# A change to a kernel

A Trainium2 kernel in raw Bass. Each change is traced through the code before it is run; then its result is given, and at the end why.

## The inputs

From the reference program:

~~~python
D_MODEL = 1024
BATCH = 1
SEQ = 256
DEPTH = 2
D_MIX = D_MODEL
MLSTM_HEADS = 4
MLSTM_DQK = D_MODEL // 8
MLSTM_DV = D_MODEL // 8
MLSTM_WIDTH = MLSTM_HEADS * MLSTM_DV
CONV_WIDTH = D_MIX - MLSTM_WIDTH
CONV_K = 3
CHUNK = 64
N_GROUPS = 4
EXPERTS_PER_GROUP = 4
TOP_K = 2
D_EXPERT = D_MODEL // 2
ALPHA = (2 * DEPTH) ** 0.25
BETA = (8 * DEPTH) ** -0.25
LN_EPS = 1e-5
IN_SIZES = (MLSTM_HEADS * MLSTM_DQK, MLSTM_HEADS * MLSTM_DQK, MLSTM_WIDTH, MLSTM_WIDTH,
            MLSTM_HEADS, MLSTM_HEADS, CONV_WIDTH, CONV_WIDTH, CONV_WIDTH)
D_IN = sum(IN_SIZES)
kernel_name = 'hybrid_mlstm_shortconv_hiermoe_deepnorm_adaln'
_drawn_inputs = setup_inputs
def setup_inputs(seed: int = 0) -> dict:
    key = jax.random.key(seed)
    ks = jax.random.split(key, 24)
    nrm = jax.random.normal
    H = MLSTM_HEADS
    G, E, F = N_GROUPS, EXPERTS_PER_GROUP, D_EXPERT
    x = nrm(ks[0], (BATCH, SEQ, D_MODEL), jnp.float32)
    c = nrm(ks[1], (BATCH, D_MODEL), jnp.float32)
    w_ada = nrm(ks[2], (DEPTH, D_MODEL, 6 * D_MODEL)) * (0.2 * D_MODEL ** -0.5)
    b_ada = 0.02 * nrm(ks[3], (DEPTH, 6 * D_MODEL))
    w_in = nrm(ks[4], (DEPTH, D_MODEL, D_IN)) * D_MODEL ** -0.5
    b_i = 0.1 * nrm(ks[5], (DEPTH, H))
    b_f = jnp.linspace(3.0, 6.0, H)[None, :] + 0.1 * nrm(ks[6], (DEPTH, H))
    b_gates = jnp.concatenate([b_i, b_f], axis=-1)
    mh_norm_w = 1.0 + 0.02 * nrm(ks[7], (DEPTH, MLSTM_WIDTH))
    w_conv = nrm(ks[8], (DEPTH, CONV_K, CONV_WIDTH)) * CONV_K ** -0.5
    w_out = nrm(ks[9], (DEPTH, D_MIX, D_MODEL)) * (BETA * D_MIX ** -0.5)
    ln1_g = 1.0 + 0.02 * nrm(ks[10], (DEPTH, D_MODEL))
    ln1_b = 0.02 * nrm(ks[11], (DEPTH, D_MODEL))
    w_grp = nrm(ks[12], (DEPTH, D_MODEL, G)) * D_MODEL ** -0.5
    b_grp = 0.01 * nrm(ks[13], (DEPTH, G))
    w_router = nrm(ks[14], (DEPTH, D_MODEL, G * E)) * D_MODEL ** -0.5
    b_router = 0.01 * nrm(ks[15], (DEPTH, G * E))
    w_gate = nrm(ks[16], (DEPTH, G, E, D_MODEL, F)) * D_MODEL ** -0.5
    w_up = nrm(ks[17], (DEPTH, G, E, D_MODEL, F)) * D_MODEL ** -0.5
    w_down = nrm(ks[18], (DEPTH, G, E, F, D_MODEL)) * (BETA * F ** -0.5)
    ln2_g = 1.0 + 0.02 * nrm(ks[19], (DEPTH, D_MODEL))
    ln2_b = 0.02 * nrm(ks[20], (DEPTH, D_MODEL))
    return {'x': x, 'c': c, 'w_ada': w_ada, 'b_ada': b_ada, 'w_in': w_in, 'b_gates': b_gates,
            'mh_norm_w': mh_norm_w, 'w_conv': w_conv, 'w_out': w_out, 'ln1_g': ln1_g,
            'ln1_b': ln1_b, 'w_grp': w_grp, 'b_grp': b_grp, 'w_router': w_router,
            'b_router': b_router, 'w_gate': w_gate, 'w_up': w_up, 'w_down': w_down,
            'ln2_g': ln2_g, 'ln2_b': ln2_b}
def setup_inputs(seed=0):
    import zlib
    import numpy as np
    out = dict(_drawn_inputs(seed))
    spreads = {}
    factors = {'mh_norm_w': 8.0, 'b_grp': 23.018, 'b_router': 20.486}
    for name, (base, spread) in spreads.items():
        noise = np.random.default_rng([zlib.crc32(name.encode()), seed]).standard_normal(out[name].shape)
        drawn = base * np.exp(spread * noise) if base else spread * noise
        out[name] = jnp.asarray(drawn.astype(out[name].dtype))
    for name, factor in factors.items():
        out[name] = (out[name] * factor).astype(out[name].dtype)
    return out
~~~

## The kernel

This version passes the check below. Parts that the changes do not touch are left out, as marked.

~~~python
from contextlib import ExitStack
import concourse.bass as bass
from concourse import mybir
ACT = mybir.ActivationFunctionType
ALU = mybir.AluOpType
AX = mybir.AxisListType
F32 = mybir.dt.float32
BF16 = mybir.dt.bfloat16
I32 = mybir.dt.int32
P = 128
HEADS = 4
EPS = 1e-5
CAP = 64
MASKED = -1e30
def trunk_kernel(nc, x, c, w_ada, b_ada, w_in, b_gates, mh_norm_w, w_conv, w_out, ln1_g, ln1_b,
                 w_grp, b_grp, w_router, b_router, w_gate, w_up, w_down, ln2_g, ln2_b, out):
    _, SEQ, D = x.shape
    DEPTH = w_in.shape[0]
    G, E, _, F = w_gate.shape[1:]
    T = SEQ // P
    KC = D // P
    FC = F // P
    DK = D // 8
    WM = HEADS * DK
    CH = WM // P
    EXPERTS = G * E
    PAIRS = EXPERTS // 2
    ROUNDS = SEQ // CAP
    NMOD = 6 * D // P
    ALPHA = float((2 * DEPTH) ** 0.25)
    SCALE = float(DK) ** -0.5
    assert T == 2 and DK == P and WM == 512 and 2 * CAP == P and CH == HEADS and F == 512
    RING = 6
    COLS = 512
    ADA1, PROJ, ADA2, WOUT, ADA3, ADA4, MOE = 0, 4, 11, 13, 15, 19, 21
    UNITS = MOE + 6 * PAIRS
    NBLK = 24
    COL_GATES = 4 * WM
    PROJ_COL = [0, WM, 2 * WM, 3 * WM, COL_GATES + 8 + WM, COL_GATES + 8 + 2 * WM, COL_GATES + 8]
    ADA_UNIT = [ADA1 + i for i in range(4)] + [ADA2, ADA2 + 1] + [ADA3 + i for i in range(4)] + [ADA4, ADA4 + 1]
    ctx = ExitStack()
    with ctx:
        def sb(name, shape, dt=F32):
            return ctx.enter_context(nc.sbuf_tensor(name, shape, dt))
        def sem(name):
            return ctx.enter_context(nc.semaphore(name))
        bank = [ctx.enter_context(nc.psum_tensor(f"bank{i}", [P, COLS], F32)) for i in range(8)]
        ring = [sb(f"ring{i}", [P, KC, COLS]) for i in range(RING)]
        w_gates_sb = sb("w_gates_sb", [P, DEPTH, KC, 8])
        w_route_sb = sb("w_route_sb", [P, DEPTH, KC, G + EXPERTS])
        ident = sb("ident", [P, P])
        causal = sb("causal", [P, 3 * P])
        before = sb("before", [P, P])
# ... lines 54 to 61 left out
        zeros = sb("zeros", [P, COLS], BF16)
        b_gates_col = sb("b_gates_col", [8, DEPTH])
        b_route_col = sb("b_route_col", [G + EXPERTS, DEPTH])
        b_ada_col = sb("b_ada_col", [P, DEPTH, NMOD])
        w_conv_col = sb("w_conv_col", [P, DEPTH, 3 * CH])
        cond = sb("cond", [P, KC, 32])
        mh_w = sb("mh_w", [P, WM])
# ... lines 69 to 73 left out
        X = sb("X", [P, T, D])
# ... lines 75 to 86 left out
        expo = sb("expo", [P, HEADS, 3 * P])
        b_ada_rows = expo[0:NMOD, 0, 0:DEPTH * P].rearrange("r (l p) -> r l p", l=DEPTH)
        w_conv_rows = expo[0:3 * CH, 1, 0:DEPTH * P].rearrange("r (l p) -> r l p", l=DEPTH)
        c_rows = expo[0:KC, 2, 0:P]
        cums = [sb(f"cums{i}", [8, P + SEQ]) for i in range(2)]
        maxs = [sb(f"maxs{i}", [HEADS, P + SEQ]) for i in range(2)]
        a_col = sb("a_col", [P, T, HEADS])
        exp_neg_m = sb("exp_neg_m", [P, T, HEADS])
        den = sb("den", [P, T, HEADS])
        dmax = sb("dmax", [P, T, HEADS])
        stats_h = sb("stats_h", [P, T * HEADS, 6])
        mv_h = sb("mv_h", [P, T * HEADS, 2])
        stats = sb("stats", [P, T, 2, 6])
        mv = sb("mv", [P, T, 2])
        var = sb("var", [P, 8])
        lnv = sb("lnv", [P, 8])
        rstd = sb("rstd", [P, 8])
        nt = sb("nt", [P, 8])
        tmp = sb("tmp", [P, COLS])
        logT = sb("logT", [G + EXPERTS, SEQ])
        logit = sb("logit", [P, T, G + EXPERTS])
        gmax = sb("gmax", [P, T, 1])
        grp1 = sb("grp1", [P, T, G])
        ew = sb("ew", [P, T, G, E])
        sel = sb("sel", [P, T, E])
        sel2 = sb("sel2", [P, T, E])
        top1 = sb("top1", [P, T, E])
        top2 = sb("top2", [P, T, E])
        m1 = sb("m1", [P, T, 1])
        m2 = sb("m2", [P, T, 1])
        sc = sb("sc", [P, T, E])
        scm = sb("scm", [P, T, 1])
        dif = sb("dif", [P, T, G + 1])
        dexp = sb("dexp", [P, T, G + 1])
        wsum = sb("wsum", [P, T, 3])
        both = sb("both", [P, T, E])
        wboth = sb("wboth", [P, T, E])
        comb = sb("comb", [P, T, EXPERTS])
        mask = sb("mask", [P, T, EXPERTS])
        pos = sb("pos", [P, T, EXPERTS])
        pmax = sb("pmax", [P, 1])
        pall = sb("pall", [1, 1])
        flag = sb("flag", [1, DEPTH], I32)
        disp = [ccT[:, i, :].rearrange("p (t s) -> p t s", t=T) for i in range(2)]
        dispw = [ccT[:, 2 + i, :].rearrange("p (t s) -> p t s", t=T) for i in range(2)]
        xg = qT[:, :, :].rearrange("p h s -> p (h s)").rearrange("p (k s) -> p k s", k=KC)
        dn = kT[:, :, :].rearrange("p h s -> p (h s)")
        sg, hh = o_sig[:, 0, :], o_sig[:, 1, :]
        hhT = hb[:, 0, :].rearrange("p (f s) -> p f s", f=FC)
        combT = hb[:, 1, 0:SEQ]
        landed = [sem(f"landed{i}") for i in range(RING)]
        x_landed = sem("x_landed")
        c_landed = sem("c_landed")
        cols_landed = sem("cols_landed")
        small_landed = sem("small_landed")
        route_landed = sem("route_landed")
        rows_landed = sem("rows_landed")
        consts = sem("consts")
        const_step = sem("const_step")
        dve_consts = sem("dve_consts")
        cT_ready, cond_ready, cols_ready, cols_copied = sem("cT_ready"), sem("cond_ready"), sem("cols_ready"), sem("cols_copied")
        ada_sum, ada_part, ada_ext = sem("ada_sum"), sem("ada_part"), sem("ada_ext")
        mod_ready, gate_row_ready = sem("mod_ready"), sem("gate_row_ready")
        xT_ready, uT_act, uT_dve = sem("xT_ready"), sem("uT_act"), sem("uT_dve")
        gates_ready, neg_ready, ln_ready, cum_ready = sem("gates_ready"), sem("neg_ready"), sem("ln_ready"), sem("cum_ready")
        aF_ready, rows_ready, bcast_ready = sem("aF_ready"), sem("rows_ready"), sem("bcast_ready")
        expm_ready, arg_ready, exp_ready = sem("expm_ready"), sem("arg_ready"), sem("exp_ready")
        proj_done, proj_act, proj_dve = sem("proj_done"), sem("proj_act"), sem("proj_dve")
        score_done, prob_ready, pv_done = sem("score_done"), sem("prob_ready"), sem("pv_done")
        hvar_ready, hrs_ready, h_ready, hT_done, hT_copied = sem("hvar_ready"), sem("hrs_ready"), sem("h_ready"), sem("hT_done"), sem("hT_copied")
        mix_done, var_ready, rs_ready, x_ready = sem("mix_done"), sem("var_ready"), sem("rs_ready"), sem("x_ready")
        logT_done, logT_copied, logit_done = sem("logT_done"), sem("logT_copied"), sem("logit_done")
        dif_ready, dexp_ready, mask_ready, pos_done = sem("dif_ready"), sem("dexp_ready"), sem("mask_ready"), sem("pos_done")
        pmax_ready, pmaxT_done, flag_ready = sem("pmax_ready"), sem("pmaxT_done"), sem("flag_ready")
        y_done = sem("y_done")
        dve_step, act_step = sem("dve_step"), sem("act_step")
        stored = sem("stored")
        class ExpertSems:
            def __init__(self, tag):
                self.disp = sem(f"disp_built{tag}")
                self.dispw = sem(f"dispw_built{tag}")
                self.gath = sem(f"gathered{tag}")
                self.xg_act = sem(f"xg_act{tag}")
                self.xg_dve = sem(f"xg_dve{tag}")
                self.gate = sem(f"gate_done{tag}")
                self.up = sem(f"up_done{tag}")
                self.sg = sem(f"silu_ready{tag}")
                self.hh = sem(f"hidden_ready{tag}")
                self.hT = sem(f"hiddenT_done{tag}")
                self.hTc = sem(f"hiddenT_copied{tag}")
                self.cT = sem(f"combineT_done{tag}")
                self.cTc = sem(f"combineT_copied{tag}")
                self.down = sem(f"down_done{tag}")
                self.dn_act = sem(f"down_act{tag}")
                self.dn_dve = sem(f"down_dve{tag}")
                self.added = sem(f"pair_added{tag}")
        main = ExpertSems("")
        over = [ExpertSems(f"_over{l}") for l in range(DEPTH)]
        over_landed = [[sem(f"over_landed{l}_{j}") for j in range(6)] for l in range(DEPTH)]
        wg_all = w_gate.rearrange("l g e (k h p) f -> p (l g e k) h f", p=P, h=2)
        wu_all = w_up.rearrange("l g e (k h p) f -> p (l g e k) h f", p=P, h=2)
        wd_all = w_down.rearrange("l g e (k p) n -> p (l g e k) n", p=P)
        def unit_source(l, u):
            if u in ADA_UNIT:
                w, col = w_ada, ADA_UNIT.index(u) * COLS
            elif u < ADA2:
                w, col = w_in, PROJ_COL[u - PROJ]
            else:
                w, col = w_out, (u - WOUT) * COLS
            return w[l].rearrange("(k p) n -> p k n", p=P)[:, :, col:col + COLS]
        def slot(l, u):
            return (l * UNITS + u) % RING
        def arrived(eng, l, u, more=0):
            eng.wait_ge(landed[slot(l, u)], 16 * ((l * UNITS + u) // RING + 1) + 16 * more)
        def blocks_before(u):
            return [4, 8, 10, 12, 16, 20, 24][u]
        def released(eng, l, u):
            if u in ADA_UNIT:
                eng.wait_ge(ada_sum, 12 * l + ADA_UNIT.index(u) + 1)
            elif u < ADA2:
                eng.wait_ge(proj_done, NBLK * l + blocks_before(u - PROJ))
            elif u < MOE:
                eng.wait_ge(mix_done, 4 * l + 2 * (u - WOUT) + 2)
            else:
                pair, j = divmod(u - MOE, 6)
                expert_released(eng, PAIRS * l + pair, j)
        def expert_released(eng, n, j):
            eng.wait_ge((main.gate, main.up, main.down)[j // 2], 2 * n + j % 2 + 1)
        def expert_dma(eng, l, p, j, s, signal):
            first = (l * EXPERTS + 2 * p) * 4
            rows = slice(first, first + 8) if isinstance(first, int) else bass.ds(first, 8)
            h = j % 2
            src = (wg_all, wu_all)[j // 2][:, rows, h, :] if j < 4 else wd_all[:, rows, h * COLS:(h + 1) * COLS]
            eng.dma_start(ring[s][:, :, :], src).then_inc(signal, 16)
        block = ctx.enter_context(nc.Block())
        @block.sync
        def _(sp):
            sp.dma_start(c_rows, c.rearrange("a (k p) -> (a k) p", p=P)).then_inc(c_landed, 16)
            for l in range(DEPTH):
                sp.dma_start(b_ada_rows[:, l, :], b_ada[l].rearrange("(k p) -> k p", p=P)).then_inc(cols_landed, 16)
                sp.dma_start(w_conv_rows[:, l, :], w_conv[l].rearrange("k (c p) -> (k c) p", p=P)).then_inc(cols_landed, 16)
            for t in range(T):
                sp.dma_start(X[:, t, :], x[0, t * P:(t + 1) * P, :]).then_inc(x_landed, 16)
            for l in range(DEPTH):
                for u in range(MOE):
                    if l * UNITS + u >= RING:
                        prev = (l, u - RING) if u >= RING else (l - 1, UNITS + u - RING)
                        released(sp, *prev)
                    sp.dma_start(ring[slot(l, u)][:, :, :], unit_source(l, u)).then_inc(landed[slot(l, u)], 16)
                for j in range(6):
                    released(sp, l, MOE + j - RING)
                    expert_dma(sp, l, 0, j, slot(l, MOE + j), landed[slot(l, MOE + j)])
                with sp.Fori(1, PAIRS) as p:
                    for j in range(6):
                        expert_released(sp, PAIRS * l + p - 1, j)
                        expert_dma(sp, l, p, j, slot(l, MOE + j), landed[slot(l, MOE + j)])
                sp.wait_ge(flag_ready, l + 1)
                more = sp.value_load(flag[0:1, l:l + 1])
                with sp.If(more != 0):
                    sp.wait_ge(main.down, 2 * PAIRS * (l + 1))
                    with sp.Fori(0, ROUNDS - 1) as r:
                        with sp.Fori(0, PAIRS) as p:
                            for j in range(6):
                                sp.wait_ge(over[l].down, 2 * (r * PAIRS + p))
                                expert_dma(sp, l, p, j, slot(l, MOE + j), over_landed[l][j])
                    sp.wait_ge(over[l].down, 2 * (ROUNDS - 1) * PAIRS)
            for t in range(T):
                sp.wait_ge(x_ready, 2 * T * (DEPTH - 1) + T + t + 1)
                sp.dma_start(out[0, t * P:(t + 1) * P, :], X[:, t, :]).then_inc(stored, 16)
            sp.wait_ge(stored, 16 * T)
        @block.gpsimd
        def _(pool):
            def select(t, pattern, base, cm, op, fill):
                return pool.affine_select(out=t, in_=t, compare_op=op, fill=fill, base=base,
                                          pattern=pattern, channel_multiplier=cm)
            def load_rows(l, which):
                g, b = ((ln1_g, ln1_b), (ln2_g, ln2_b))[which]
                gt = (2, 5)[which]
                pool.dma_start(gate_row[:, which, :], b_ada[l, gt * D:(gt + 1) * D].partition_broadcast(P)).then_inc(rows_landed, 16)
                pool.dma_start(ln_g[:, which, :], g[l].partition_broadcast(P)).then_inc(rows_landed, 16)
                pool.dma_start(ln_b[:, which, :], b[l].partition_broadcast(P)).then_inc(rows_landed, 16)
                if which == 0:
                    pool.dma_start(mh_w[:, :], mh_norm_w[l].partition_broadcast(P)).then_inc(rows_landed, 16)
            pool.memset(ident[:, :], 0.0).then_inc(const_step, 1)
            pool.memset(partials[:, :], 0.0).then_inc(const_step, 1)
            pool.memset(causal[:, :], 0.0).then_inc(const_step, 1)
            pool.memset(before[:, :], 1.0).then_inc(const_step, 1)
            pool.memset(ones[:, :], 1.0).then_inc(const_step, 1)
            pool.memset(pick_i[:, :], 0.0).then_inc(const_step, 1)
            pool.memset(pick_f[:, :], 0.0).then_inc(const_step, 1)
            pool.memset(pick_negf[:, :], 0.0).then_inc(const_step, 1)
            pool.memset(head_row[:, :, :], 0.0).then_inc(const_step, 1)
            pool.wait_ge(const_step, 9)
            select(ident[:, :], [[-1, P]], 0, 1, ALU.not_equal, 1.0).then_inc(const_step, 1)
            for r in range(4):
                pool.wait_ge(const_step, 10 + r)
                pool.memset(partials[32 * r:32 * r + 1, :], 1.0).then_inc(const_step, 1)
            pool.wait_ge(const_step, 14)
            select(causal[:, 0:SEQ], [[1, SEQ]], 0, -1, ALU.is_ge, MASKED).then_inc(const_step, 1)
            select(causal[:, SEQ:SEQ + P], [[1, P]], 0, -1, ALU.is_ge, MASKED).then_inc(const_step, 1)
            select(before[:, :], [[1, P]], 0, -1, ALU.is_gt, 0.0).then_inc(const_step, 1)
            select(pick_i[:, :], [[-1, HEADS]], 0, 1, ALU.not_equal, 1.0).then_inc(const_step, 1)
            select(pick_f[:, :], [[-1, HEADS]], -HEADS, 1, ALU.not_equal, 1.0).then_inc(const_step, 1)
            select(pick_negf[:, :], [[-1, HEADS]], -HEADS, 1, ALU.not_equal, -1.0).then_inc(const_step, 1)
            select(head_row[:, :, :], [[-1, HEADS], [0, P]], 0, 1, ALU.not_equal, 1.0).then_inc(const_step, 1)
            pool.iota(slots[:, :], pattern=[[1, CAP]], base=0, channel_multiplier=0,
                      allow_small_or_imprecise_dtypes=True).then_inc(const_step, 1)
            pool.iota(prefer[:, :], pattern=[[-1, G]], base=G, channel_multiplier=0,
                      allow_small_or_imprecise_dtypes=True).then_inc(const_step, 1)
            pool.wait_ge(const_step, 23)
            pool.memset(tmp[:, 0:1], 0.0).then_inc(consts, 1)
            for l in range(DEPTH):
                if l:
                    pool.wait_ge(x_ready, 2 * T * l)
                arrived(pool, l, PROJ + 1)
                load_rows(l, 0)
                load_rows(l, 1)
        @block.tensor
        def _(pe):
# ... lines 306 to 316 left out
            def ada_extract(l, i):
                pe.wait_ge(ada_part, 12 * l + i + 1)
                if i // 2 in (2, 5):
                    last = pe.matmul(bank[4 + i % 2][:, :], partials[:, :], part[:, i % 2, :], start=True, stop=True)
                else:
                    for q in range(4):
                        last = pe.matmul(bank[6][:, 4 * i + q:4 * i + q + 1], part[:, i % 2, q * P:(q + 1) * P],
                                         partials[:, 0:1], start=True, stop=True)
                last.then_inc(ada_ext, 1)
            def ada_units(l, first, n):
                for i in range(first, first + n):
                    ada_unit(l, i)
                    if i > first:
                        ada_extract(l, i - 1)
                ada_extract(l, first + n - 1)
            def transpose_x(ready, value, step):
                for t in range(T):
                    pe.wait_ge(ready, value + t * step)
                    for kc in range(KC):
                        o = (kc % 2) * SEQ + t * P
                        last = pe.transpose(bank[kc // 2][:, o:o + P], X[:, t, kc * P:(kc + 1) * P], ident[:, :])
                        if kc % 2 and t == T - 1:
                            last.then_inc(xT_ready, 1)
            def wait_block(l, b):
                if b >= 4:
                    if b - 4 < 16:
                        pe.wait_ge(proj_act, 16 * l + b - 3)
                    else:
                        pe.wait_ge(proj_dve, 8 * l + b - 19)
            def proj_channels(l, u, b0):
                arrived(pe, l, PROJ + u)
                w = ring[slot(l, PROJ + u)]
                for q in range(4):
                    wait_block(l, b0 + q)
                    for kc in range(KC):
                        last = pe.matmul(bank[4 + (b0 + q) % 4][:, 0:SEQ], w[:, kc, q * P:(q + 1) * P],
                                         uT[:, kc, :], start=(kc == 0), stop=(kc == KC - 1))
                    last.then_inc(proj_done, 1)
            def proj_tokens(l, u, b0):
                arrived(pe, l, PROJ + u)
                w = ring[slot(l, PROJ + u)]
                for t in range(T):
                    wait_block(l, b0 + t)
                    for kc in range(KC):
                        last = pe.matmul(bank[4 + (b0 + t) % 4][:, :], uT[:, kc, t * P:(t + 1) * P],
                                         w[:, kc, :], start=(kc == 0), stop=(kc == KC - 1))
                    last.then_inc(proj_done, 1)
            def gather(S, n, b):
                pe.wait_ge(S.disp, n + 1)
                for kc in range(KC):
                    for t in range(T):
                        last = pe.matmul(bank[6 + kc // 4][:, (kc % 4) * P:(kc % 4 + 1) * P],
                                         X[:, t, kc * P:(kc + 1) * P], disp[b][:, t, :],
                                         start=(t == 0), stop=(t == T - 1))
                    if kc % 4 == 3:
                        last.then_inc(S.gath, 1)
            def gate_up(bk, s, here, done):
                for h in range(2):
                    here(h)
                    for k in range(4):
                        for j in range(2):
                            last = pe.matmul(bank[bk][CAP * j:CAP * (j + 1), :], xg[:, 2 * k + h, CAP * j:CAP * (j + 1)],
                                             ring[s[h]][:, 4 * j + k, :], start=(h == 0 and k == 0),
                                             stop=(h == 1 and k == 3), tile_position=(0, CAP * j))
                    last.then_inc(done, 1)
            def hidden_T(S, n):
                pe.wait_ge(S.hh, n + 1)
                for f in range(FC):
                    last = pe.transpose(bank[6][:, f * P:(f + 1) * P], hh[:, f * P:(f + 1) * P], ident[:, :])
                last.then_inc(S.hT, 1)
            def combine_T(S, n, b):
                pe.wait_ge(S.dispw, n + 1)
                for t in range(T):
                    last = pe.transpose(bank[7][:, t * P:(t + 1) * P], dispw[b][:, t, :], ident[:, :])
                last.then_inc(S.cT, 1)
# ... lines 392 to 402 left out
                                             start=(f == 0), stop=(f == FC - 1), tile_position=(0, CAP * j))
                    last.then_inc(S.down, 1)
            def combine(S, n):
                pe.wait_ge(S.dn_act, n + 1)
                pe.wait_ge(S.dn_dve, n + 1)
                pe.wait_ge(S.cTc, n + 1)
                for t in range(T):
                    for half in range(2):
                        last = pe.matmul(bank[2 * t + half][:, :], combT[:, t * P:(t + 1) * P],
                                         dn[:, half * COLS:(half + 1) * COLS], start=False, stop=False,
                                         skip_group_check=True)
                last.then_inc(S.added, 1)
            def pair(l, p, b, first=False, final=False):
                n = PAIRS * l + p
                turn = p
                s = [slot(l, MOE + j) for j in range(6)]
                pe.wait_ge(main.xg_act, n + 1)
                pe.wait_ge(main.xg_dve, n + 1)
                gate_up(4, s[0:2], lambda i: arrived(pe, l, MOE + i, turn), main.gate)
                if first:
                    pe.wait_ge(flag_ready, l + 1)
                else:
                    combine(main, n - 1)
                gate_up(5, s[2:4], lambda i: arrived(pe, l, MOE + 2 + i, turn), main.up)
                if not final:
                    gather(main, n + 1, 1 - b)
                    pe.wait_ge(main.xg_act, n + 2)
                hidden_T(main, n)
                if not final:
                    pe.wait_ge(main.xg_dve, n + 2)
                combine_T(main, n, b)
                down(main, n, s[4:6], lambda i: arrived(pe, l, MOE + 4 + i, turn))
            pe.wait_ge(consts, 1)
            pe.wait_ge(c_landed, 16)
            pe.transpose(bank[6][:, 256:256 + KC], c_rows, ident[0:KC, 0:KC]).then_inc(cT_ready, 1)
            pe.wait_ge(cols_landed, 16 * 2 * DEPTH)
            for i in range(DEPTH):
                pe.transpose(bank[7][:, 64 * i:64 * i + NMOD], b_ada_rows[:, i, :], ident[0:NMOD, 0:NMOD])
                last = pe.transpose(bank[7][:, 128 + 16 * i:128 + 16 * i + 3 * CH], w_conv_rows[:, i, :],
                                    ident[0:3 * CH, 0:3 * CH])
            last.then_inc(cols_ready, 1)
            transpose_x(x_landed, 16 * T, 0)
            pe.wait_ge(cond_ready, 1)
            for l in range(DEPTH):
                ada_units(l, 0, 4)
                if l:
                    transpose_x(x_ready, 2 * T * l - T + 1, 1)
                pe.wait_ge(uT_act, 8 * l + 4)
                pe.wait_ge(uT_dve, 8 * l + 4)
                pe.wait_ge(small_landed, 16 * 2 * DEPTH)
                for kc in range(KC):
                    last = pe.matmul(bank[3][0:8, 0:SEQ], w_gates_sb[:, l, kc, :], uT[:, kc, :],
                                     start=(kc == 0), stop=(kc == KC - 1))
                last.then_inc(gates_ready, 1)
                proj_channels(l, 0, 0)
                pe.wait_ge(cum_ready, l + 1)
                pe.matmul(bank[2][0:HEADS, 0:SEQ], pick_i[:, :], gate_pre, start=True, stop=False)
                pe.matmul(bank[2][0:HEADS, 0:SEQ], pick_negf[:, :], cums[0][:, P:P + SEQ], start=False, stop=True)
                pe.matmul(bank[2][0:HEADS, SEQ:2 * SEQ], pick_f[:, :], cums[0][:, P:P + SEQ],
                          start=True, stop=True).then_inc(aF_ready, 1)
                proj_channels(l, 1, 4)
                pe.wait_ge(rows_ready, l + 1)
                for t in range(T):
                    pe.transpose(bank[3][:, 8 * t:8 * t + HEADS], a_row[:, t * P:(t + 1) * P], ident[0:HEADS, 0:HEADS])
                    pe.transpose(bank[2][:, 8 * t:8 * t + HEADS], neg_m[:, t * P:(t + 1) * P], ident[0:HEADS, 0:HEADS])
                for h in range(HEADS):
                    last = pe.matmul(bank[h // 2][:, (h % 2) * SEQ:(h % 2 + 1) * SEQ], head_row[:, h, :],
                                     neg_g, start=True, stop=True)
                last.then_inc(bcast_ready, 1)
                proj_tokens(l, 2, 8)
                pe.wait_ge(proj_act, 16 * l + 8)
                pe.wait_ge(arg_ready, HEADS * (l + 1))
                pe.wait_ge(expm_ready, l + 1)
                for h in range(HEADS):
                    pe.matmul(bank[h][:, 0:SEQ], kT[:, h, 0:P], qT[:, h, :], start=True, stop=True)
                    pe.matmul(bank[h][:, SEQ:SEQ + P], kT[:, h, P:SEQ], qT[:, h, P:SEQ],
                              start=True, stop=True).then_inc(score_done, 1)
                proj_tokens(l, 3, 10)
                proj_channels(l, 4, 12)
                pe.wait_ge(proj_act, 16 * l + 10)
                for h in range(HEADS):
                    pe.wait_ge(prob_ready, HEADS * l + h + 1)
                    pe.matmul(bank[h][:, 0:DK + 1], expo[:, h, 0:P], v_ext[:, 0, h, :], start=True, stop=True)
                    pe.matmul(bank[h][:, DK + 1:2 * DK + 2], expo[:, h, P:SEQ], v_ext[:, 0, h, :], start=True, stop=False)
                    pe.matmul(bank[h][:, DK + 1:2 * DK + 2], expo[:, h, SEQ:SEQ + P], v_ext[:, 1, h, :],
                              start=False, stop=True).then_inc(pv_done, 1)
                proj_channels(l, 5, 16)
                proj_channels(l, 6, 20)
                pe.wait_ge(proj_dve, 8 * l + 8)
                ada_units(l, 4, 2)
                pe.wait_ge(h_ready, l + 1)
                pe.wait_ge(gate_row_ready, 4 * l + 2)
                for h in range(HEADS):
                    for t in range(T):
                        o = (h % 2) * SEQ + t * P
                        last = pe.transpose(bank[4 + h // 2][:, o:o + P], hb[:, t, h * DK:(h + 1) * DK], ident[:, :])
                    if h % 2:
                        last.then_inc(hT_done, 1)
                pe.wait_ge(hT_copied, 2 * (l + 1))
# ... lines 502 to 512 left out
                pe.wait_ge(uT_dve, 8 * l + 8)
                pe.wait_ge(route_landed, 16 * 4 * DEPTH)
                for kc in range(KC):
                    last = pe.matmul(bank[6][0:G + EXPERTS, 0:SEQ], w_route_sb[:, l, kc, :], uT[:, kc, :],
# ... lines 517 to 545 left out
                with pe.If(more != 0):
                    S = over[l]
# ... lines 548 to 553 left out
                            pe.wait_ge(S.xg_dve, n + 1)
                            here = lambda j: pe.wait_ge(over_landed[l][j], 16 * n + 16)
                            gate_up(4, s[0:2], lambda i: here(i), S.gate)
                            gate_up(5, s[2:4], lambda i: here(2 + i), S.up)
                            hidden_T(S, n)
                            combine_T(S, n, 0)
                            down(S, n, s[4:6], lambda i: here(4 + i))
                            combine(S, n)
                pe.matmul(bank[0][:, :], zeros[:, 0:P], zeros[:, :], start=False, stop=True,
                          skip_group_check=True).then_inc(y_done, 1)
        @block.scalar
        def _(act):
            steps = [0]
            def link(ins):
                steps[0] += 1
                ins.then_inc(act_step, 1)
                act.wait_ge(act_step, steps[0])
            def ada_copies(l, first, n):
                for i in range(first, first + n):
                    act.wait_ge(ada_sum, 12 * l + i + 1)
                    if 12 * l + i >= 2:
                        act.wait_ge(ada_ext, 12 * l + i - 1)
                    act.activation(part[:, i % 2, :], bank[4 + i % 2][:, :], ACT.Copy).then_inc(ada_part, 1)
            def modulate(l, which):
                for kc in (2, 3, 6, 7):
                    act.wait_ge(xT_ready, 8 * l + 4 * which + kc // 2 + 1)
                    act.activation(uT[:, kc, :], bank[kc // 2][:, (kc % 2) * SEQ:(kc % 2 + 1) * SEQ], ACT.Identity,
                                   bias=mod[:, 2 * which, kc:kc + 1], scale=mod[:, 2 * which + 1, kc:kc + 1]).then_inc(uT_act, 1)
            def rsqrt(first, n, ready, value, done):
                act.wait_ge(ready, value)
                link(act.activation(lnv[:, first:first + n], var[:, first:first + n], ACT.Ln))
                act.activation(rstd[:, first:first + n], lnv[:, first:first + n], ACT.Exp, scale=-0.5).then_inc(done, 1)
            def ln_rsqrt(l, which, t):
                rsqrt(t, 1, var_ready, T * (2 * l + which) + t + 1, rs_ready)
            def xg_half(S, n):
                act.wait_ge(S.gath, 2 * n + 1)
                for kc in range(4):
                    last = act.activation(xg[:, kc, :], bank[6][:, kc * P:(kc + 1) * P], ACT.Identity,
                                          bias=mod[:, 2, kc:kc + 1], scale=mod[:, 3, kc:kc + 1])
                last.then_inc(S.xg_act, 1)
            def silu(S, n):
                act.wait_ge(S.gate, 2 * n + 2)
                act.wait_ge(S.hh, n)
                act.activation(sg, bank[4][:, :], ACT.Silu).then_inc(S.sg, 1)
            def copies(S, n):
                act.wait_ge(S.hT, n + 1)
                act.activation(hb[:, 0, :], bank[6][:, :], ACT.Copy).then_inc(S.hTc, 1)
                act.wait_ge(S.down, 2 * n + 1)
                act.activation(dn[:, 0:COLS], bank[6][:, :], ACT.Copy).then_inc(S.dn_act, 1)
            for l in range(DEPTH):
                act.dma_start(b_gates_col[:, l:l + 1], b_gates[l].rearrange("(k a) -> k a", a=1)).then_inc(small_landed, 16)
                act.dma_start(w_gates_sb[:, l, :, :], w_in[l].rearrange("(k p) n -> p k n", p=P)[:, :, COL_GATES:COL_GATES + 8]).then_inc(small_landed, 16)
            act.wait_ge(cT_ready, 1)
            for kc in range(KC):
                last = act.activation(cond[:, kc, :], bank[6][:, 256 + kc:257 + kc].to_broadcast([P, 32]), ACT.Silu)
            last.then_inc(cond_ready, 1)
            for l in range(DEPTH):
                done = T if l else 0
                ada_copies(l, done, 4 - done)
                if l == 0:
                    for i in range(DEPTH):
                        act.dma_start(b_route_col[0:G, i:i + 1], b_grp[i].rearrange("(k a) -> k a", a=1)).then_inc(route_landed, 16)
                        act.dma_start(b_route_col[G:G + EXPERTS, i:i + 1], b_router[i].rearrange("(k a) -> k a", a=1)).then_inc(route_landed, 16)
                        act.dma_start(w_route_sb[:, i, :, 0:G], w_grp[i].rearrange("(k p) n -> p k n", p=P)).then_inc(route_landed, 16)
                        act.dma_start(w_route_sb[:, i, :, G:G + EXPERTS], w_router[i].rearrange("(k p) n -> p k n", p=P)).then_inc(route_landed, 16)
                act.wait_ge(mod_ready, 2 * l + 1)
                modulate(l, 0)
                act.wait_ge(neg_ready, l + 1)
                link(act.activation(gate_ln, gate_neg, ACT.Exp))
                act.activation(gate_ln, gate_ln, ACT.Ln, bias=1.0).then_inc(ln_ready, 1)
                for b in range(8):
                    act.wait_ge(proj_done, NBLK * l + b + 1)
                    act.activation((qT, kT)[b // 4][:, b % 4, :], bank[4 + b % 4][:, 0:SEQ], ACT.Copy).then_inc(proj_act, 1)
                act.wait_ge(bcast_ready, l + 1)
                act.activation(exp_neg_m[:, :, :], bank[2][:, 0:16].rearrange("p (t c) -> p t c", t=T)[:, :, 0:HEADS],
                               ACT.Exp).then_inc(expm_ready, 1)
                for h in range(HEADS):
                    act.wait_ge(arg_ready, HEADS * l + h + 1)
                    act.activation(expo[:, h, :], expo[:, h, :], ACT.Exp).then_inc(exp_ready, 1)
                for t in range(T):
                    act.wait_ge(proj_done, NBLK * l + 9 + t)
                    if t == 0:
                        act.wait_ge(dve_consts, 1)
                    act.activation(v_ext[:, t, :, 0:DK], bank[4 + t][:, :].rearrange("p (h d) -> p h d", h=HEADS),
                                   ACT.Copy).then_inc(proj_act, 1)
                for t in range(T):
                    act.wait_ge(proj_done, NBLK * l + 11 + t)
                    act.activation(o_sig[:, t, :], bank[6 + t][:, :], ACT.Exp, scale=-1.0).then_inc(proj_act, 1)
                for q in range(CH):
                    act.wait_ge(proj_done, NBLK * l + 13 + q)
                    act.activation(ccT[:, q, :], bank[4 + q][:, 0:SEQ], ACT.Copy).then_inc(proj_act, 1)
                rsqrt(0, T * HEADS, hvar_ready, l + 1, hrs_ready)
                ada_copies(l, 4, 2)
                for b in range(2):
                    act.wait_ge(hT_done, 2 * l + b + 1)
                    act.activation(mixT[:, 2 * b:2 * b + 2, :], bank[4 + b][:, :].rearrange("p (h s) -> p h s", h=2),
                                   ACT.Copy).then_inc(hT_copied, 1)
                ln_rsqrt(l, 0, 0)
                ada_copies(l, 6, 2)
                ln_rsqrt(l, 0, 1)
                ada_copies(l, 8, 2)
                act.wait_ge(mod_ready, 2 * l + 2)
                modulate(l, 1)
                act.wait_ge(dif_ready, l + 1)
                act.activation(dexp[:, :, :], dif[:, :, :], ACT.Exp).then_inc(dexp_ready, 1)
                ada_copies(l, 10, 2)
                xg_half(main, PAIRS * l)
                def pair(p, final=False):
                    n = PAIRS * l + p
                    silu(main, n)
                    if not final:
                        xg_half(main, n + 1)
                    copies(main, n)
# ... lines 667 to 678 left out
                for t in range(T):
                    if l + 1 < DEPTH:
                        ada_copies(l + 1, t, 1)
                    ln_rsqrt(l, 1, t)
        @block.vector
        def _(dve):
            steps = [0]
            def link(ins):
                steps[0] += 1
                ins.then_inc(dve_step, 1)
                dve.wait_ge(dve_step, steps[0])
            def modulate(l, which):
                for kc in (0, 1, 4, 5):
                    dve.wait_ge(xT_ready, 8 * l + 4 * which + kc // 2 + 1)
                    dve.tensor_scalar(uT[:, kc, :], bank[kc // 2][:, (kc % 2) * SEQ:(kc % 2 + 1) * SEQ],
                                      mod[:, 2 * which + 1, kc:kc + 1], mod[:, 2 * which, kc:kc + 1],
                                      ALU.mult, ALU.add).then_inc(uT_dve, 1)
            def newton(first, n, ready, value):
                dve.wait_ge(ready, value)
                link(dve.tensor_tensor(nt[:, first:first + n], rstd[:, first:first + n], rstd[:, first:first + n], ALU.mult))
                link(dve.tensor_tensor(nt[:, first:first + n], nt[:, first:first + n], var[:, first:first + n], ALU.mult))
                link(dve.tensor_scalar(nt[:, first:first + n], nt[:, first:first + n], -0.5, 1.5, ALU.mult, ALU.add))
                link(dve.tensor_tensor(rstd[:, first:first + n], rstd[:, first:first + n], nt[:, first:first + n], ALU.mult))
            def gate_rows(l, which, i0):
                for half in range(2):
                    dve.wait_ge(ada_ext, 12 * l + i0 + half + 1)
                    cols = slice(half * COLS, (half + 1) * COLS)
                    dve.scalar_tensor_tensor(out=gate_row[:, which, cols], in0=bank[4 + half][:, :], scalar=1.0,
                                             in1=gate_row[:, which, cols], op0=ALU.add, op1=ALU.add).then_inc(gate_row_ready, 1)
            def shift_scale(l):
                dve.wait_ge(ada_ext, 12 * l + 10)
                dve.tensor_tensor(mod[:, 2, :], bank[6][:, 3 * KC:4 * KC], b_ada_col[:, l, 3 * KC:4 * KC], ALU.add)
                dve.scalar_tensor_tensor(out=mod[:, 3, :], in0=bank[6][:, 4 * KC:5 * KC], scalar=1.0,
                                         in1=b_ada_col[:, l, 4 * KC:5 * KC], op0=ALU.add, op1=ALU.add).then_inc(mod_ready, 1)
# ... lines 713 to 723 left out
                def moments(t):
                    link(dve.bn_aggr(mv[:, t, :], stats[:, t, :, :].rearrange("p a b -> p (a b)")))
                    dve.tensor_scalar(var[:, t:t + 1], mv[:, t, 1:2], EPS, None, ALU.add).then_inc(var_ready, 1)
                def centre(t):
                    link(dve.scalar_tensor_tensor(out=X[:, t, :], in0=X[:, t, :], scalar=mv[:, t, 0:1],
                                                  in1=ln_g[:, which, :], op0=ALU.subtract, op1=ALU.mult))
                def finish(t):
                    newton(t, 1, rs_ready, T * (2 * l + which) + t + 1)
                    dve.scalar_tensor_tensor(out=X[:, t, :], in0=X[:, t, :], scalar=rstd[:, t:t + 1],
                                             in1=ln_b[:, which, :], op0=ALU.mult, op1=ALU.add).then_inc(x_ready, 1)
# ... lines 734 to 752 left out
            def first_of(value, biggest, chosen):
                link(dve.tensor_tensor(sc[:, :, :], value, biggest.to_broadcast([P, T, E]), ALU.is_equal))
                link(dve.tensor_tensor(sc[:, :, :], sc[:, :, :], prefer[:, :].unsqueeze(1).to_broadcast([P, T, E]), ALU.mult))
                link(dve.tensor_reduce(scm[:, :, :], sc[:, :, :], AX.X, ALU.max))
                link(dve.tensor_tensor(chosen, sc[:, :, :], scm[:, :, :].to_broadcast([P, T, E]), ALU.is_equal))
            def halves(e0):
                for j in range(2):
                    e = e0 + j
                    yield slice(CAP * j, CAP * (j + 1)), slice(e, e + 1) if isinstance(e, int) else bass.ds(e, 1)
            def build_disp(S, e0, b):
                for half, e in halves(e0):
                    for t in range(T):
                        last = dve.tensor_scalar(disp[b][:, t, half], slots[:, :], pos[:, t, e], None, ALU.is_equal)
                last.then_inc(S.disp, 1)
            def build_dispw(S, e0, b):
                for half, e in halves(e0):
                    for t in range(T):
                        last = dve.tensor_scalar(dispw[b][:, t, half], slots[:, :], pos[:, t, e], comb[:, t, e],
                                                 ALU.is_equal, ALU.mult)
                last.then_inc(S.dispw, 1)
            def build(S, e0, b):
                build_disp(S, e0, b)
                build_dispw(S, e0, b)
            def xg_half(S, n):
                dve.wait_ge(S.gath, 2 * n + 2)
                for kc in range(4, KC):
                    last = dve.tensor_scalar(xg[:, kc, :], bank[7][:, (kc - 4) * P:(kc - 3) * P], mod[:, 3, kc:kc + 1],
                                             mod[:, 2, kc:kc + 1], ALU.mult, ALU.add)
                last.then_inc(S.xg_dve, 1)
            def hidden(S, n):
                dve.wait_ge(S.sg, n + 1)
                dve.wait_ge(S.up, 2 * n + 2)
                dve.wait_ge(S.hT, n)
                dve.tensor_tensor(hh, sg, bank[5][:, :], ALU.mult).then_inc(S.hh, 1)
            def combine_copy(S, n):
                dve.wait_ge(S.cT, n + 1)
                dve.tensor_copy(combT, bank[7][:, 0:SEQ]).then_inc(S.cTc, 1)
            def down_copy(S, n):
                dve.wait_ge(S.down, 2 * n + 2)
                dve.tensor_copy(dn[:, COLS:2 * COLS], bank[7][:, :]).then_inc(S.dn_dve, 1)
            dve.memset(zeros[:, :], 0.0)
            dve.memset(v_ext[:, :, :, DK:DK + 1], 1.0)
            dve.memset(zT[:, :, 0:2], 0.0)
            for i in range(2):
                dve.memset(cums[i][:, 0:P], 0.0)
                last = dve.memset(maxs[i][:, 0:P], 0.0)
            last.then_inc(dve_consts, 1)
            dve.wait_ge(dve_consts, 1)
            dve.wait_ge(consts, 1)
            for l in range(DEPTH):
                if l == 0:
                    dve.wait_ge(cols_ready, 1)
                    for i in range(DEPTH):
                        dve.tensor_copy(b_ada_col[:, i, :], bank[7][:, 64 * i:64 * i + NMOD])
                        last = dve.tensor_copy(w_conv_col[:, i, :], bank[7][:, 128 + 16 * i:128 + 16 * i + 3 * CH])
                    last.then_inc(cols_copied, 1)
                    dve.wait_ge(cols_copied, 1)
                dve.wait_ge(ada_ext, 12 * l + 4)
                dve.tensor_tensor(mod[:, 0, :], bank[6][:, 0:KC], b_ada_col[:, l, 0:KC], ALU.add)
                last = dve.scalar_tensor_tensor(out=mod[:, 1, :], in0=bank[6][:, KC:2 * KC], scalar=1.0,
                                                in1=b_ada_col[:, l, KC:2 * KC], op0=ALU.add, op1=ALU.add)
                last.then_inc(mod_ready, 1)
                dve.wait_ge(mod_ready, 2 * l + 1)
                modulate(l, 0)
                dve.wait_ge(gates_ready, l + 1)
                dve.wait_ge(small_landed, 16 * 2 * DEPTH)
                link(dve.tensor_scalar(gate_pre, bank[3][0:8, 0:SEQ], b_gates_col[:, l:l + 1], None, ALU.add))
                dve.scalar_tensor_tensor(out=gate_neg, in0=gate_pre, scalar=-1.0, in1=gate_pre,
                                         op0=ALU.mult, op1=ALU.min).then_inc(neg_ready, 1)
                dve.wait_ge(ln_ready, l + 1)
                link(dve.scalar_tensor_tensor(out=cums[0][:, P:P + SEQ], in0=gate_pre, scalar=0.0,
                                              in1=gate_ln, op0=ALU.min, op1=ALU.subtract))
                for i in range(8):
                    s, a, b = 1 << i, cums[i % 2], cums[1 - i % 2]
                    ins = dve.tensor_tensor(b[:, P:P + SEQ], a[:, P:P + SEQ], a[:, P - s:P - s + SEQ], ALU.add)
                    if i < 7:
                        link(ins)
                ins.then_inc(cum_ready, 1)
                dve.wait_ge(aF_ready, l + 1)
                dve.tensor_copy(a_row, bank[2][0:HEADS, 0:SEQ])
                link(dve.tensor_copy(maxs[0][:, P:P + SEQ], bank[2][0:HEADS, 0:SEQ]))
                for i in range(8):
                    s, a, b = 1 << i, maxs[i % 2], maxs[1 - i % 2]
                    link(dve.tensor_tensor(b[:, P:P + SEQ], a[:, P:P + SEQ], a[:, P - s:P - s + SEQ], ALU.max))
                link(dve.tensor_scalar(maxs[0][:, P:P + SEQ], maxs[0][:, P:P + SEQ], 0.0, None, ALU.max))
                dve.tensor_scalar(neg_g, maxs[0][:, P:P + SEQ], -1.0, None, ALU.mult)
                dve.scalar_tensor_tensor(out=neg_m, in0=bank[2][0:HEADS, SEQ:2 * SEQ], scalar=-1.0,
                                         in1=maxs[0][:, P:P + SEQ], op0=ALU.mult, op1=ALU.subtract).then_inc(rows_ready, 1)
                dve.wait_ge(bcast_ready, l + 1)
                link(dve.tensor_copy(a_col[:, :, :], bank[3][:, 0:16].rearrange("p (t c) -> p t c", t=T)[:, :, 0:4]))
                for h in range(HEADS):
                    g = bank[h // 2][:, (h % 2) * SEQ:(h % 2 + 1) * SEQ]
                    dve.scalar_tensor_tensor(out=expo[:, h, 0:SEQ], in0=g, scalar=a_col[:, 0, h:h + 1],
                                             in1=causal[:, 0:SEQ], op0=ALU.add, op1=ALU.add)
                    dve.scalar_tensor_tensor(out=expo[:, h, SEQ:SEQ + P], in0=g[:, P:SEQ], scalar=a_col[:, 1, h:h + 1],
                                             in1=causal[:, SEQ:SEQ + P], op0=ALU.add, op1=ALU.add).then_inc(arg_ready, 1)
                for h in range(HEADS):
                    dve.wait_ge(score_done, HEADS * l + h + 1)
                    dve.wait_ge(exp_ready, HEADS * l + h + 1)
                    dve.scalar_tensor_tensor(out=expo[:, h, :], in0=bank[h][:, 0:SEQ + P], scalar=SCALE,
                                             in1=expo[:, h, :], op0=ALU.mult, op1=ALU.mult).then_inc(prob_ready, 1)
                dve.wait_ge(proj_act, 16 * l + 12)
                link(dve.tensor_scalar(o_sig[:, :, :], o_sig[:, :, :], 1.0, None, ALU.add))
                link(dve.reciprocal(o_sig[:, :, :], o_sig[:, :, :]))
                dve.wait_ge(expm_ready, l + 1)
                for h in range(HEADS):
                    dve.wait_ge(pv_done, HEADS * l + h + 1)
                    last = dve.tensor_copy(den[:, :, h:h + 1], bank[h][:, 0:2 * DK + 2].rearrange("p (t d) -> p t d", t=T)[:, :, DK:DK + 1])
                link(last)
                link(dve.scalar_tensor_tensor(out=dmax[:, :, :], in0=den[:, :, :], scalar=-1.0, in1=den[:, :, :],
                                              op0=ALU.mult, op1=ALU.max))
                link(dve.tensor_tensor(dmax[:, :, :], dmax[:, :, :], exp_neg_m[:, :, :], ALU.max))
                link(dve.reciprocal(dmax[:, :, :], dmax[:, :, :]))
                for h in range(HEADS):
                    for t in range(T):
# ... lines 868 to 906 left out
                dve.wait_ge(logT_done, l + 1)
                dve.wait_ge(route_landed, 16 * 4 * DEPTH)
                dve.tensor_scalar(logT[:, :], bank[6][0:G + EXPERTS, 0:SEQ], b_route_col[:, l:l + 1], None,
                                  ALU.add).then_inc(logT_copied, 1)
# ... lines 911 to 971 left out
                with dve.If(more != 0):
                    S = over[l]
# ... lines 974 to 988 left out
_INS = ['x', 'c', 'w_ada', 'b_ada', 'w_in', 'b_gates', 'mh_norm_w', 'w_conv', 'w_out', 'ln1_g', 'ln1_b',
        'w_grp', 'b_grp', 'w_router', 'b_router', 'w_gate', 'w_up', 'w_down', 'ln2_g', 'ln2_b']
def kernel(**inputs):
# ... lines 992 to 997 left out
    for name in _INS:
        a = _np.ascontiguousarray(inputs[name])
        arrays[f"in_{name}_dram"] = a
        args.append(nc.dram_tensor(f"in_{name}_dram", a.shape, _mybir.dt.from_np(a.dtype), kind="ExternalInput").ap())
    args.append(nc.dram_tensor("out_dram", arrays["in_x_dram"].shape, _mybir.dt.float32, kind="ExternalOutput").ap())
# ... lines 1003 to 1006 left out
~~~

## The check

Each version is built for the chip and then run in the instruction-level simulator with its race detector on. The run must end, and the outputs must be finite and agree with the reference within bounds. A version can fail by a data race, a semaphore race, a deadlock, NaN or inf, wrong values, a read of memory that it has not written, or a refusal by the build. The simulator fills memory that was never written with NaN and refuses most reads of bytes that still belong to an earlier tile.

## Change 1, to the kernel above

~~~diff
--- before.py
+++ after.py
@@ -138,7 +138,7 @@
         x_landed = sem("x_landed")
         c_landed = sem("c_landed")
         cols_landed = sem("cols_landed")
-        small_landed = sem("small_landed")
+        small_landed = [sem(f"small_landed{l}") for l in range(DEPTH)]
         route_landed = sem("route_landed")
         rows_landed = sem("rows_landed")
         consts = sem("consts")
@@ -218,6 +218,9 @@
             h = j % 2
             src = (wg_all, wu_all)[j // 2][:, rows, h, :] if j < 4 else wd_all[:, rows, h * COLS:(h + 1) * COLS]
             eng.dma_start(ring[s][:, :, :], src).then_inc(signal, 16)
+        def load_gates(eng, l):
+            eng.dma_start(b_gates_col[:, l:l + 1], b_gates[l].rearrange("(k a) -> k a", a=1)).then_inc(small_landed[l], 16)
+            eng.dma_start(w_gates_sb[:, l, :, :], w_in[l].rearrange("(k p) n -> p k n", p=P)[:, :, COL_GATES:COL_GATES + 8]).then_inc(small_landed[l], 16)
         block = ctx.enter_context(nc.Block())
         @block.sync
         def _(sp):
@@ -449,7 +452,7 @@
                     transpose_x(x_ready, 2 * T * l - T + 1, 1)
                 pe.wait_ge(uT_act, 8 * l + 4)
                 pe.wait_ge(uT_dve, 8 * l + 4)
-                pe.wait_ge(small_landed, 16 * 2 * DEPTH)
+                pe.wait_ge(small_landed[l], 16 * 2)
                 for kc in range(KC):
                     last = pe.matmul(bank[3][0:8, 0:SEQ], w_gates_sb[:, l, kc, :], uT[:, kc, :],
                                      start=(kc == 0), stop=(kc == KC - 1))
@@ -600,9 +603,7 @@
                 act.activation(hb[:, 0, :], bank[6][:, :], ACT.Copy).then_inc(S.hTc, 1)
                 act.wait_ge(S.down, 2 * n + 1)
                 act.activation(dn[:, 0:COLS], bank[6][:, :], ACT.Copy).then_inc(S.dn_act, 1)
-            for l in range(DEPTH):
-                act.dma_start(b_gates_col[:, l:l + 1], b_gates[l].rearrange("(k a) -> k a", a=1)).then_inc(small_landed, 16)
-                act.dma_start(w_gates_sb[:, l, :, :], w_in[l].rearrange("(k p) n -> p k n", p=P)[:, :, COL_GATES:COL_GATES + 8]).then_inc(small_landed, 16)
+            load_gates(act, 0)
             act.wait_ge(cT_ready, 1)
             for kc in range(KC):
                 last = act.activation(cond[:, kc, :], bank[6][:, 256 + kc:257 + kc].to_broadcast([P, 32]), ACT.Silu)
@@ -611,6 +612,8 @@
                 done = T if l else 0
                 ada_copies(l, done, 4 - done)
                 if l == 0:
+                    for i in range(1, DEPTH):
+                        load_gates(act, i)
                     for i in range(DEPTH):
                         act.dma_start(b_route_col[0:G, i:i + 1], b_grp[i].rearrange("(k a) -> k a", a=1)).then_inc(route_landed, 16)
                         act.dma_start(b_route_col[G:G + EXPERTS, i:i + 1], b_router[i].rearrange("(k a) -> k a", a=1)).then_inc(route_landed, 16)
@@ -815,7 +818,7 @@
                 dve.wait_ge(mod_ready, 2 * l + 1)
                 modulate(l, 0)
                 dve.wait_ge(gates_ready, l + 1)
-                dve.wait_ge(small_landed, 16 * 2 * DEPTH)
+                dve.wait_ge(small_landed[l], 16 * 2)
                 link(dve.tensor_scalar(gate_pre, bank[3][0:8, 0:SEQ], b_gates_col[:, l:l + 1], None, ALU.add))
                 dve.scalar_tensor_tensor(out=gate_neg, in0=gate_pre, scalar=-1.0, in1=gate_pre,
                                          op0=ALU.mult, op1=ALU.min).then_inc(neg_ready, 1)
~~~

### Trace

1. The diff, hunk by hunk.
- Hunk 1: `small_landed` becomes a list of DEPTH = 2 semaphores, `small_landed0` and `small_landed1`. One more semaphore is used in total.
- Hunk 2: a new helper `load_gates(eng, l)` issues two DMAs, into `b_gates_col[:, l:l+1]` and `w_gates_sb[:, l, :, :]`, each adding 16 to `small_landed[l]`.
- Hunk 3: the tensor engine's wait before the gates matmul becomes `small_landed[l] >= 32`.
- Hunk 4: the prologue loop on the scalar queue shrinks to `load_gates(act, 0)`.
- Hunk 5: `load_gates(act, i)` for i = 1 is issued inside layer 0, after `ada_copies(0, 0, 4)` and before the route loads.
- Hunk 6: the vector engine's wait becomes `small_landed[l] >= 32`.

2. Hunk 1, the semaphore count. The Trainium skill's overview gives 256 hardware semaphores per NeuronCore. Printed names: `landed` 6; `x_landed` to `rows_landed` 6; `consts`, `const_step`, `dve_consts` 3, running 15. The cT group 4 (19), ada 3 (22), mod 2 (24), xT 3 (27), gates 4 (31), aF 3 (34), expm 3 (37), proj 3 (40), score 3 (43), hvar group 5 (48), mix 4 (52), logT 3 (55), dif 4 (59), pmax 3 (62), `y_done` 1 (63), the two steps 2 (65), `stored` 1 (66). `ExpertSems` holds 17, times 3 is 51 (117). `over_landed` is 12 (129). The change makes it 130. The names `small_landed0` and `small_landed1` collide with no printed name. 130 is below the 256 on the core, of which some are reserved.

3. Hunk 2, scoping. `load_gates` is defined inside `with ctx`, beside `expert_dma`, before the block. It uses `b_gates_col`, `b_gates`, `w_gates_sb`, `w_in`, `P`, `COL_GATES` and `small_landed`, all bound before that point. Does any engine body rebind one of them? `b_gates` and `w_in` are parameters of `trunk_kernel`, and the nested `unit_source` reads `w_in` without assigning it. The helper's parameter `l` is its own. The names resolve.

4. Hunk 2, operands. The source `b_gates[l].rearrange("(k a) -> k a", a=1)` has shape [8, 1] and the destination column is [8, 1]. `w_in[l].rearrange(...)[:, :, 2048:2056]` has shape [128, 8, 8], and `w_gates_sb[:, l, :, :]` has [128, 8, 8]. COL_GATES = 4 * 512 = 2048 and the slice takes the eight gate columns, as before. The issuing engine is `act`, the same queue, with float32 on both sides, so there is no cast. Both DMAs are legal for that queue by the skill's account of plain transfers from ACT.

5. Hunks 3 and 6, counts by layer. For l = 0: two DMAs of 16 reach 32, and the wait is 16 * 2 = 32. For l = 1: `range(1, 2)` gives i = 1 alone, again two DMAs, so 32. DEPTH = 2 gives no middle trip. Could a wait be met by a mix of partial increments? The threshold 32 is the full total of each semaphore, so both DMAs must have completed all 16. The skill's DMA page warns that intermediate values can be met early by another DMA's partial increments; here no intermediate value is waited on. The old code waited on the total 64 with four DMAs. Nothing clears these semaphores and no DMA adds after the total.

6. Leftover uses of the old name. The printed waits on `small_landed` are in the tensor engine's gates step and the vector engine's gate step; both are edited. The left-out ranges could in principle hold another use, such as lines 306 to 316 or 517 to 545. A use there of a list as a semaphore would fail the build. The buffers it protects, `b_gates_col` and `w_gates_sb`, have their printed readers only at the two edited places, and nothing printed suggests a third. Lines left out are not guessed at.

7. First readers of the bytes. Layer 0: the tensor engine's matmul reads `w_gates_sb[:, 0, kc, :]` after `small_landed[0] >= 32`. The vector engine reads `b_gates_col[:, 0:1]` after its own wait on the same. Layer 1: both wait on `small_landed[1] >= 32`, then read slice 1. Is slice 1 written while slice 0 is read? The bytes are disjoint: `w_gates_sb` holds slice l at offset l * 8 * 8 * 4 = 256 bytes per partition, and `b_gates_col` column l at 4 bytes. A simultaneous DMA write of column 1 beside a vector read of column 0 touches adjacent, distinct elements. With the 4-byte column, does the write cover neighbours? Skill pages mention read-modify-write in SDMA below 512 bytes as a rate matter, and the old code's two column loads were also concurrent and adjacent. In `b_gates_col` the one new overlap is a column-1 write with a column-0 read, and a read of unchanged bytes gives the same value.

8. Deadlock on the scalar queue. When is the layer 1 load issued? After `ada_copies(0, 0, 4)`, which waits `ada_sum` 1 to 4 and `ada_ext` 1 and 2 (i = 2 waits 12*0+2-1 = 1, i = 3 waits 2). Those come from the tensor engine's `ada_units(0, 0, 4)`, which runs before its gates wait. `ada_unit` is left out, but `cond_ready` precedes it, and that comes from the scalar queue after only `cT_ready`. The tensor engine's layer 0 gates wait needs `small_landed[0]`, issued first of all on the queue. So no wait in layer 0 depends on the moved DMAs, except none; the layer 1 waits come long after. The chain is acyclic.

9. Does the shift delay or disorder the route loads? They follow with `route_landed` unchanged: 4 DMAs per layer, total 16 * 8 = 128, and the waits `16 * 4 * DEPTH` = 128 still match. `act.wait_ge(mod_ready, 1)` and the `modulate` call follow unaltered.

10. What went with the removed block? The removed loop carried no waits. Was the wait on all four loads guarding something else, such as the route loads or other scalar DMAs? `cols_landed`, `c_landed` and `route_landed` have their own waits. Neither buffer is an alias of another: both come from their own `sb(...)` call, so nothing earlier occupies the bytes that the later load writes.

11. Weighing. The riskiest new access is layer 1's read of `w_gates_sb[:, 1, kc, :]`, whose load is now issued mid-layer 0; `pe.wait_ge(small_landed[l], 16 * 2)` covers its full count, and the vector wait covers `b_gates_col`. No fault was met in scoping, counts, ordering or values, so the forecast is that the version passes.

Verdict before the run: it passes the check (chance of passing: 96 in 100).

### Result

The version passed the check.

## Why change 1 passed

A near version failed with a semaphore race:

~~~text
SemaphoreRace: PE (I-524) waits for semaphore $109 small_landed >= 32, which can be met by Activation (I-2569) (incremented it to 16), Activation (I-2570) (incremented it to 32) and also by Activation (I-2590) (incremented it to 48), Activation (I-2591) (incremented it to 64): on hardware the wait may pass after either.
~~~

From that version to this one:

~~~diff
--- before.py
+++ after.py
@@ -139,5 +139,5 @@
         c_landed = sem("c_landed")
         cols_landed = sem("cols_landed")
-        small_landed = sem("small_landed")
+        small_landed = [sem(f"small_landed{l}") for l in range(DEPTH)]
         route_landed = sem("route_landed")
         rows_landed = sem("rows_landed")
@@ -220,6 +220,6 @@
             eng.dma_start(ring[s][:, :, :], src).then_inc(signal, 16)
         def load_gates(eng, l):
-            eng.dma_start(b_gates_col[:, l:l + 1], b_gates[l].rearrange("(k a) -> k a", a=1)).then_inc(small_landed, 16)
-            eng.dma_start(w_gates_sb[:, l, :, :], w_in[l].rearrange("(k p) n -> p k n", p=P)[:, :, COL_GATES:COL_GATES + 8]).then_inc(small_landed, 16)
+            eng.dma_start(b_gates_col[:, l:l + 1], b_gates[l].rearrange("(k a) -> k a", a=1)).then_inc(small_landed[l], 16)
+            eng.dma_start(w_gates_sb[:, l, :, :], w_in[l].rearrange("(k p) n -> p k n", p=P)[:, :, COL_GATES:COL_GATES + 8]).then_inc(small_landed[l], 16)
         block = ctx.enter_context(nc.Block())
         @block.sync
@@ -453,5 +453,5 @@
                 pe.wait_ge(uT_act, 8 * l + 4)
                 pe.wait_ge(uT_dve, 8 * l + 4)
-                pe.wait_ge(small_landed, 16 * 2 * (l + 1))
+                pe.wait_ge(small_landed[l], 16 * 2)
                 for kc in range(KC):
                     last = pe.matmul(bank[3][0:8, 0:SEQ], w_gates_sb[:, l, kc, :], uT[:, kc, :],
@@ -819,5 +819,5 @@
                 modulate(l, 0)
                 dve.wait_ge(gates_ready, l + 1)
-                dve.wait_ge(small_landed, 16 * 2 * (l + 1))
+                dve.wait_ge(small_landed[l], 16 * 2)
                 link(dve.tensor_scalar(gate_pre, bank[3][0:8, 0:SEQ], b_gates_col[:, l:l + 1], None, ALU.add))
                 dve.scalar_tensor_tensor(out=gate_neg, in0=gate_pre, scalar=-1.0, in1=gate_pre,
~~~

The place most likely to break was the layer 0 wait in the tensor engine, `pe.wait_ge(small_landed[l], 16 * 2)`. The change lets layer 0 start its gates matmul before layer 1's gate weights have landed, so the wait must be for layer 0's two DMAs alone.

The near version kept one semaphore with `pe.wait_ge(small_landed, 16 * 2 * (l + 1))`. Its message says that `small_landed >= 32` can be met by Activation I-2569 and I-2570, the first pair, and also by I-2590 and I-2591, likely the layer 1 pair issued after the `ada_copies` call. All four add 16 to one count, so 32 does not say which two loads landed. The message states this rule. The Trainium skill's DMA page gives the reason: engines finish independently, and two DMAs in flight on one semaphore let a later one's increments fill an earlier one's count.

In this version `small_landed = [sem(f"small_landed{l}") for l in range(DEPTH)]` gives each layer its own count. Each receives exactly two increments of 16, and `16 * 2` is its full total, so no other DMA can meet it. The vector engine's wait is split likewise. The kernel before the change waited for 64, the total of all four, which was also unambiguous.

The trace in hindsight. Step 5 decided it: each semaphore's threshold of 32 is its full total, and no intermediate value is waited on. It also recounted the old total of 64 correctly.

In step 8, "So no wait in layer 0 depends on the moved DMAs, except none" is garbled but its claim holds, since layer 0's waits use `small_landed[0]`. Its conclusion rests partly on `ada_unit`, which is left out, as the step says. Step 6 also rests on left-out lines for further uses of the old name; the pass settles that doubt, as any such use would have met a list where a semaphore is expected. The semaphore total in step 2 omits nothing printed: 66 + 51 + 12 = 129, then 130.

The adjacency doubt in step 7 is settled for the simulator only; on a chip it is not run.

To carry over. When part of a group of DMAs sharing one semaphore is moved later and a reader waits for only the earlier part, check that every increment of that semaphore which the wait does not count is ordered after the wait or after the increments it counts; a semaphore whose full total is the waited value meets this.
